# A change to a kernel

A Trainium2 kernel in Tile. Each change is traced through the code before it is run; then its result is given, and at the end why.

## The inputs

From the reference program:

~~~python
D_MODEL = 1024
BATCH = 1
SEQ = 512
DEPTH = 2
HEAD_DIM = 64
BLOCK_Q = 128
NORM_EPS = 1e-6
MLA_HEADS = 8
MLA_Q_RANK = 256
MLA_KV_RANK = 128
MLA_NOPE = 64
MLA_ROPE = 32
MLA_V = 64
ROPE_BASE = 10000.0
DIFF_HEADS = 4
DIFF_QK = 64
DIFF_V = 2 * DIFF_QK
DIL_CONFIGS = ((128, 1), (512, 4), (2048, 16))
DIL_GROUPS = len(DIL_CONFIGS)
DIL_HEADS_PER_GROUP = 4
SB_HEADS = 4
D_FF = 2816
CONV_WIDTH = 3
EVEN_SPLITS = (MLA_Q_RANK, MLA_KV_RANK, MLA_ROPE,
               DIFF_HEADS * 2 * DIFF_QK, DIFF_HEADS * 2 * DIFF_QK, DIFF_HEADS * DIFF_V)
EVEN_IN = sum(EVEN_SPLITS)
EVEN_OUT = MLA_HEADS * MLA_V + DIFF_HEADS * DIFF_V
DIL_QKV = DIL_GROUPS * DIL_HEADS_PER_GROUP * HEAD_DIM
SB_QKV = SB_HEADS * HEAD_DIM
ODD_SPLITS = (DIL_QKV, DIL_QKV, DIL_QKV, SB_QKV, SB_QKV, SB_QKV)
ODD_IN = sum(ODD_SPLITS)
ODD_OUT = DIL_HEADS_PER_GROUP * HEAD_DIM + SB_QKV
N_EVEN = (DEPTH + 1) // 2
N_ODD = DEPTH // 2
kernel_name = "hybrid_mla_diff_dilated_stickbreak_convffn"
def setup_inputs(seed: int = 0) -> dict:
    key = jax.random.key(seed)
    ks = iter(jax.random.split(key, 32))
    def nrm(shape, scale):
        return jax.random.normal(next(ks), shape, jnp.float32) * scale
    def gain(shape):
        return 1.0 + nrm(shape, 0.05)
    D = D_MODEL
    return {
        "x": nrm((BATCH, SEQ, D), 1.0),
        "ev_pre_g": gain((N_EVEN, D)),
        "ev_w_in": nrm((N_EVEN, D, EVEN_IN), D ** -0.5),
        "ev_cq_g": gain((N_EVEN, MLA_Q_RANK)),
        "ev_w_uq": nrm((N_EVEN, MLA_Q_RANK, MLA_HEADS * (MLA_NOPE + MLA_ROPE)), MLA_Q_RANK ** -0.5),
        "ev_ckv_g": gain((N_EVEN, MLA_KV_RANK)),
        "ev_w_ukv": nrm((N_EVEN, MLA_KV_RANK, MLA_HEADS * (MLA_NOPE + MLA_V)), MLA_KV_RANK ** -0.5),
        "ev_lam_q1": nrm((N_EVEN, DIFF_QK), 0.1),
        "ev_lam_k1": nrm((N_EVEN, DIFF_QK), 0.1),
        "ev_lam_q2": nrm((N_EVEN, DIFF_QK), 0.1),
        "ev_lam_k2": nrm((N_EVEN, DIFF_QK), 0.1),
        "ev_subln_g": gain((N_EVEN, DIFF_V)),
        "ev_w_out": nrm((N_EVEN, EVEN_OUT, D), EVEN_OUT ** -0.5),
        "ev_post_g": gain((N_EVEN, D)),
        "od_pre_g": gain((N_ODD, D)),
        "od_w_in": nrm((N_ODD, D, ODD_IN), D ** -0.5),
        "od_w_out": nrm((N_ODD, ODD_OUT, D), ODD_OUT ** -0.5),
        "od_post_g": gain((N_ODD, D)),
        "ffn_pre_g": gain((DEPTH, D)),
        "ffn_w_up": nrm((DEPTH, D, 2 * D_FF), D ** -0.5),
        "ffn_conv_w": nrm((DEPTH, CONV_WIDTH, 2 * D_FF), CONV_WIDTH ** -0.5),
        "ffn_conv_b": nrm((DEPTH, 2 * D_FF), 0.01),
        "ffn_w_down": nrm((DEPTH, D_FF, D), D_FF ** -0.5),
        "ffn_post_g": gain((DEPTH, D)),
    }
def setup_inputs(seed=0):
    import zlib
    import numpy as np
    out = dict(_drawn_inputs(seed))
    spreads = {}
    factors = {'ev_cq_g': 7.048,
     'ev_ckv_g': 3.572,
     'ev_lam_q2': 15.49,
     'ev_lam_k2': 56.303,
     'ffn_conv_b': 4.863,
     'ev_lam_q1': 8.0,
     'ev_lam_k1': 8.0,
     'ev_subln_g': 4.455}
    for name, (base, spread) in spreads.items():
        noise = np.random.default_rng([zlib.crc32(name.encode()), seed]).standard_normal(out[name].shape)
        drawn = base * np.exp(spread * noise) if base else spread * noise
        out[name] = __import__('jax').numpy.asarray(drawn.astype(out[name].dtype))
    for name, factor in factors.items():
        out[name] = (out[name] * factor).astype(out[name].dtype)
    return out
~~~

## The kernel

This version passes the check below. Parts that the changes do not touch are left out, as marked.

~~~python
import math
from contextlib import ExitStack
import numpy as np
import concourse.bass as bass
import concourse.tile as tile
from concourse import mybir
F32 = mybir.dt.float32
F32R = mybir.dt.float32r
BF16 = mybir.dt.bfloat16
AF = mybir.ActivationFunctionType
ALU = mybir.AluOpType
PSUM = bass.MemoryType.PSUM
SYNC = mybir.DependencyInfo(mybir.DependencyClass.Sync, mybir.DependencyReason.DATA)
P = 128
S = 512
D = 1024
NT = S // P
KD = D // P
EPS = 1e-6
# ... lines 20 to 31 left out
class Weights:
# ... lines 33 to 35 left out
        self.raws, self.made, self.pos = [], [], 0
    def load(self):
        src, w = self.units[len(self.raws)]
        raw = self.raw_pool.tile([P, 1024], F32, tag="wraw", name="wraw", bufs=3)
        self.nc.sync.dma_start(raw[:, :w], src)
        self.raws.append(raw)
# ... lines 42 to 55 left out
        return (self.pool.tile([P, 1024], F32R, tag="wh", name="wh"),
                self.pool.tile([P, 1024], F32R, tag="wl", name="wl"))
# ... lines 58 to 63 left out
    def next(self):
        self.ahead(self.pos + self.depth)
        r = self.made[self.pos]
        self.made[self.pos] = None
        self.pos += 1
        return r
def trunk(tc, A, out):
    nc = tc.nc
    PE, ACT, DVE, POOL = nc.tensor, nc.scalar, nc.vector, nc.gpsimd
    with ExitStack() as top:
        cst = top.enter_context(tc.tile_pool(name="cst", bufs=1))
        glob = top.enter_context(tc.tile_pool(name="glob", bufs=1))
        wpool = top.enter_context(tc.tile_pool(name="wpool", bufs=5))
        chp = top.enter_context(tc.tile_pool(name="chp", bufs=2))
        gap = top.enter_context(tc.tile_pool(name="gap", bufs=1))
        GAP = 24
        def spacer(pool, w):
            POOL.memset(pool.tile([P, w], F32, tag="spacer", name="spacer", bufs=1)[:, 0:1], 0.0)
        pp = top.enter_context(tc.tile_pool(name="pp", bufs=1, space=PSUM))
        BANKS = {"a": 3, "s": 2, "t": 1, "o": 1, "n": 1}
        def bank(tag, name, *shape):
            t = pp.tile([P, S], F32, tag=tag, name=name, bufs=BANKS[tag])
            if not shape:
                return t[:]
            n = math.prod(shape)
            names = "abc"[:len(shape)]
            return t[:, :n].rearrange(f"p ({' '.join(names)}) -> p {' '.join(names)}",
                                      **dict(zip(names, shape)))
        dpool = top.enter_context(tc.tile_pool(name="dram", bufs=1, space=bass.MemoryType.DRAM))
        tc_dram = [dpool.tile([S, D], F32, tag=f"spill{n}", name=f"spill{n}") for n in range(2)]
        X = [glob.tile([P, D], F32, tag=f"X{i}", name=f"X{i}") for i in range(NT)]
# ... lines 95 to 97 left out
        epst = cst.tile([P, 4], F32, tag="epst", name="epst")
# ... lines 99 to 105 left out
        for _ in range(WARM):
# ... lines 107 to 129 left out
        W = Weights(nc, wpool, units, 5)
        def gain(name, row):
            g = glob.tile([P, D], F32, tag="gain", name="gain", bufs=2)
# ... lines 133 to 137 left out
        def rstd(ms, more=None, eps=epst):
            n = ms.shape[1]
            v = chp.tile([P, 4], F32, tag="rv", name="rv", bufs=4)
            r = chp.tile([P, 4], F32, tag="rr", name="rr", bufs=4)
            POOL.tensor_tensor(v[:, :n], ms, eps[:, :n], ALU.add)
            if more is not None:
                POOL.tensor_tensor(v[:, :n], v[:, :n], more, ALU.add)
            POOL.tensor_tensor(r[:, :n], v[:, :n], mhalf[:, :n], ALU.pow)
            return r
        def mean_square(src, eps=epst):
            w = src.shape[1]
            junk = chp.tile([P, D], BF16, tag="junk", name="junk", bufs=1)
            ms = chp.tile([P, 1], F32, tag="ms", name="ms", bufs=4)
            ACT.activation(junk[:, :w], src, AF.Square, scale=w ** -0.5, accum_out=ms[:])
# ... lines 152 to 155 left out
        def normalise(i, g, xnT, tags, xn=None):
            r = mean_square(X[i][:])
            if xn is None:
                xn = chp.tile([P, D], F32, tag="s", name="xn")
            for c in (slice(0, S), slice(S, D)):
                DVE.scalar_tensor_tensor(xn[:, c], X[i][:, c], r[:, 0:1], g[:, c], ALU.mult, ALU.mult)
            return turned(i, xnT, tags, xn)
        def turned(i, xnT, tags, xn):
            def turn():
                for n, k0 in enumerate((0, 4)):
                    tp = bank(tags[n], "tp", 4, P)
# ... lines 167 to 171 left out
        def part_of(t, ms, n, a, g, between=None, dve_first=False):
# ... lines 173 to 177 left out
            def product():
                DVE.tensor_tensor(o, a, g[:, c], ALU.mult)
            if dve_first:
                product()
            junk = chp.tile([P, D], BF16, tag="junk", name="junk", bufs=1)
            ACT.activation(junk[:, :S], a, AF.Square, scale=D ** -0.5, accum_out=ms[:, n:n + 1])
# ... lines 184 to 187 left out
        def begin(pool=None, tag="s"):
            return ((pool or chp).tile([P, D], F32, tag=tag, name="t", **({"bufs": 2} if tag in ("z", "sp") else {})),
                    begin_sum())
        def begin_sum():
            return chp.tile([P, 2], F32, tag="ms", name="ms2", bufs=4)
        def residual(i, parts, g, dst=None, at=None):
# ... lines 194 to 199 left out
            if dst is None:
                DVE.scalar_tensor_tensor(X[i][:], t[:], r[:, 0:1], X[i][:], ALU.mult, ALU.add)
                return t
            store(i, t, r, dst)
        def store(i, t, r, dst):
            for q, c in ((nc.sync, slice(0, S)), (nc.scalar if i == 1 else nc.sync, slice(S, D))):
                DVE.scalar_tensor_tensor(t[:, c], t[:, c], r[:, 0:1], X[i][:, c], ALU.mult, ALU.add)
                q.dma_start(dst[i * P:(i + 1) * P, c], t[:, c])
        def mm3(o, lh, ll, rh, rl, first, last, more=False):
            PE.matmul(o, lh, rh, start=first, stop=False, skip_group_check=more)
            PE.matmul(o, lh, rl, start=False, stop=False, skip_group_check=more)
            PE.matmul(o, ll, rh, start=False, stop=last, skip_group_check=more)
# ... lines 212 to 224 left out
        def row_product(acc, terms, first, last, halves=(0, 1)):
            for half in halves:
                c = slice(half * S, half * S + S)
                for n, (lh, ll, wh, wl) in enumerate(terms):
                    mm3(acc[half], lh, ll, wh[:, c], wl[:, c], first and n == 0, last and n == len(terms) - 1)
        def down_weights(layer, sp, g_tile, t2):
# ... lines 231 to 235 left out
            def add(o, a, b):
                DVE.tensor_tensor(o, a, b, ALU.add)
            def raw(pool, tag, k, c=slice(0, 2 * S)):
                r = pool.tile([P, 1024], F32, tag=tag, name="wraw", bufs=3)
                nc.sync.dma_start(r[:, :c.stop - c.start], src[k, :, c])
                return r
            def unit(n):
                if n < 2 * HF:
                    k = n // 2
                    h, l = W.pair()
                    if n % 2 == 0:
# ... lines 247 to 250 left out
                        add(b[:, lo], b[:, hi], a[:, lo])
                        held[k] = b
                        W.split(h, l, a, 1024)
                    else:
# ... lines 255 to 260 left out
                        W.split(h, l, b, 1024)
# ... lines 262 to 264 left out
                if n % 2 == 0:
                    h, l = g_tile() if HF - TAIL <= n // 2 < HF - TAIL + 2 else W.pair()
# ... lines 267 to 270 left out
                    W.split(h, l, c, 1024)
                else:
                    h, l = g_tile()
                    W.split(h, l, held.pop(k), S)
                return h, l
            return unit
        def ffn(layer, xnT, pending, final):
            with ExitStack() as es:
# ... lines 279 to 289 left out
                w4 = [W.next() for _ in range(4)]
                u4 = [bank(tag, "u") for tag in "ssot"]
                for half in (1, 0):
                    t = slice(half * 2 * P, (half + 1) * 2 * P)
                    for k in range(KD):
# ... lines 295 to 297 left out
                        for c in range(4):
                            b = (k % 2) * S + c * P
                            mm3(u4[c][:, t], wh[:, b:b + P], wl[:, b:b + P], xh[:, k, t], xl[:, k, t],
                                k == 0, k == KD - 1)
                early, hold, homes = [], {}, {}
                def home(key):
                    if key not in homes:
                        pool, tag = {"X": (glob, key), "g": (glob, "gain"), "s": (chp, "s"), "x": (glob, "xl")}[key[0]]
# ... lines 306 to 319 left out
                for n, f in enumerate(PAIRED):
                    y = sp.tile([P, 2, S], F32, tag="y", name="y")
                    if n == 2:
                        for i in ORDER:
                            nc.sync.dma_start(spill[i * P:(i + 1) * P, :], X[i][:])
                    for z in range(2):
                        if n < 2:
                            u = u4[2 * n + z]
                        else:
                            u = bank("as"[z], "u")
                            wh, wl = W.next()
                            for k in range(KD):
                                b = slice(k * P, (k + 1) * P)
                                mm3(u, wh[:, b], wl[:, b], xh[:, k], xl[:, k], k == 0, k == KD - 1)
                        c = cw[:, f, z]
                        ACT.activation(y[:, z], u, AF.Identity, bias=c[:, 3:4], scale=c[:, 2:3])
                        DVE.scalar_tensor_tensor(y[:, z, 1:], u[:, :S - 1], c[:, 1:2], y[:, z, 1:],
                                                 ALU.mult, ALU.add)
                        DVE.scalar_tensor_tensor(y[:, z, 2:], u[:, :S - 2], c[:, 0:1], y[:, z, 2:],
                                                 ALU.mult, ALU.add)
                    ACT.activation(y[:, 0], y[:, 0], AF.Silu)
                    v = [y[:, z].rearrange("p (a b) -> p a b", b=P) for z in range(2)]
                    if n % 2 == 0:
                        DVE.tensor_tensor(y[:, 0], y[:, 0], y[:, 1], ALU.mult)
# ... lines 344 to 347 left out
                    p2, q2, s4 = hold[k] = blocks(k)
                    if k in whole:
                        DVE.tensor_tensor(home(whole[k])[:, :S], y[:, 0], y[:, 1], ALU.mult)
                    else:
                        DVE.tensor_tensor(p2, v[0][:, 1::2], v[1][:, 1::2], ALU.mult)
                        DVE.tensor_tensor(q2, v[0][:, 0::2], v[1][:, 0::2], ALU.mult)
                    DVE.tensor_tensor(s1, q1, q2, ALU.add)
                    DVE.tensor_tensor(s2, s1, p1, ALU.subtract)
                    DVE.tensor_tensor(q1, p1, q1, ALU.subtract)
                    DVE.tensor_tensor(s4, s2, p2, ALU.subtract)
                    g = g_tile()
                    split(g[0][:], g[1][:], y1[:].rearrange("p a b -> p (a b)"))
                    early.append(g)
                tags = {"d": "tn", "a": "as", "b": "as", "c": "ao"}
                bk = {(m, s): bank(tags[m][s], "acc") for s in range(2) for m in "dabc"}
                def product(m, s, g, at, w, half, first, last, more=False, part=slice(0, S)):
                    t = slice(at * P, (at + 1) * P)
                    c = slice(half * S + part.start, half * S + part.stop)
                    mm3(bk[m, s][:, part], g[0][:, t], g[1][:, t], w[0][:, c], w[1][:, c], first, last, more)
                later = []
                def split_later():
# ... lines 369 to 376 left out
                    later.append(g)
                for k in range(HF):
                    w1, w2 = W.next(), W.next()
# ... lines 380 to 384 left out
                    if k < 3:
                        ACT.copy(t2[k], w2[0][:, :S].bitcast(F32))
                        DVE.tensor_tensor(t2[k], t2[k], w2[1][:, :S].bitcast(F32), ALU.add)
# ... lines 388 to 390 left out
                for s in range(2):
                    ACT.copy(uu[:, s], bk["d", s])
                    for m in "abc":
                        DVE.tensor_tensor(uu[:, s], uu[:, s], bk[m, s], ALU.add)
# ... lines 395 to 400 left out
                for n in range(HF - TAIL):
                    ws = [W.next(), W.next()]
# ... lines 403 to 411 left out
                    if n == 4:
                        for z in range(2):
                            early_q.append(begin(sp, "y"))
                            part_of(*early_q[z], 1, uu[:, z], g_post)
                    if n == 5:
                        for i in ORDER:
                            X[i] = glob.tile([P, D], F32, tag=f"X{i}", name=f"X{i}")
                            nc.sync.dma_start(X[i][:], spill[i * P:(i + 1) * P, :])
                while len(later) < HF:
                    split_later()
                ws = [[W.next(), W.next()] for _ in range(TAIL)]
                nx = None if final else new_xnT()
                turns = []
                if final:
                    with tc.manual_schedule(engines={DVE.engine, ACT.engine, POOL.engine}):
# ... lines 427 to 444 left out
                        v = chp.tile([P, 4], F32, tag="rv", name="rv", bufs=4)
                        POOL.tensor_tensor(v[:, 0:1], ms[:, 0:1], epst[:, 0:1], ALU.add)
                        store(*second, out)
                        quarters = [t[:, c:c + 256] for c in (S, S + 256)]
                        for n, o in enumerate(quarters):
                            c = slice(n * 256, n * 256 + 256)
                            if n:
                                bk["b", 1] = bank("n", "acc")
                            DVE.tensor_tensor(o, o if n else uu[:, 1, c], bank_done("b", 1, c)[:, c], ALU.subtract)
                            DVE.tensor_tensor_reduce(out=uu[:, 1, c], in0=o, in1=o, scale=1.0 / D, scalar=v[:, n:n + 1],
                                                     op0=ALU.mult, op1=ALU.add, accum_out=v[:, n + 1:n + 2])
                        for n, o in enumerate(quarters):
                            DVE.tensor_tensor(o, o, g_post[:, S + n * 256:S + n * 256 + 256], ALU.mult)
                        r = chp.tile([P, 4], F32, tag="rr", name="rr", bufs=4)
                        POOL.tensor_tensor(r[:, 0:1], v[:, 2:3], mhalf[:, 0:1], ALU.pow)
                        store(1, t, r, out)
                    return None, []
                def close(i, cs, at=None):
                    turns.append(normalise(i, g_next, nx, "tn", residual(i, cs, g_post, None, at)))
# ... lines 464 to 474 left out
        def even():
            with ExitStack() as es:
# ... lines 477 to 479 left out
                dv = ap.tile([P, NT, 512], F32, tag="dv", name="dv")
# ... lines 481 to 483 left out
                rbc = glob.tile([P, D], F32, tag="gain", name="rbc", bufs=2)[:, :S]
# ... lines 485 to 487 left out
                def softmax_negated(ps, table, n):
                    s = sx.tile([P, S], F32, tag="s", name="s", bufs=4)
                    st = sx.tile([P, 4], F32, tag="st", name="st", bufs=6)
                    DVE.tensor_tensor_reduce(out=s[:, :n], in0=ps, in1=table, scale=1.0, scalar=3e38,
                                             op0=ALU.add, op1=ALU.min, accum_out=st[:, 0:1])
                    ACT.activation(s[:, :n], s[:, :n], AF.Exp, bias=st[:, 0:1], scale=-1.0,
                                   accum_out=st[:, 1:2])
# ... lines 495 to 499 left out
                    yield
                    PE.matmul(o, lh, rl, start=False, stop=False)
                    yield
                    PE.matmul(o, ll, rh, start=False, stop=last)
                def diff_qk(h, z):
                    acc = bank("a", "aqk")
                    wh, wl = W.next()
                    for k in range(KD):
                        yield from one_by_one(acc, wh[:, k * P:(k + 1) * P], wl[:, k * P:(k + 1) * P],
                                              xh[:, k], xl[:, k], k == 0, k == KD - 1)
                    if z == 0:
                        DVE.scalar_tensor_tensor(dq[h], acc, -0.125, rbc, ALU.mult, ALU.mult)
                    else:
                        DVE.tensor_tensor(dk[h], acc, rbc, ALU.mult)
                def diff_v(tiles):
                    accs = [bank("a", "av") for _ in tiles]
                    for k in range(KD):
                        wh, wl = wv[k // 2]
                        c = slice((k % 2) * 512, (k % 2 + 1) * 512)
                        for a, i in zip(accs, tiles):
                            if k == 0 and i != tiles[0]:
                                yield
                            t = slice(i * P, (i + 1) * P)
                            yield from one_by_one(a, xh[:, k, t], xl[:, k, t], wh[:, c], wl[:, c], k == 0, k == KD - 1)
                    DVE.tensor_scalar(dv[:, tiles[0]], accs[0], rx[:, 0, tiles[0]:tiles[0] + 1], None, ALU.mult)
                    ACT.activation(dv[:, tiles[1]], accs[1], AF.Copy, scale=rx[:, 0, tiles[1]:tiles[1] + 1])
                class Fill:
                    def __init__(self, *parts):
                        self.parts = list(parts)
                    def __call__(self, n):
                        for _ in range(n):
                            if self.parts and next(self.parts[0], True):
# ... lines 532 to 534 left out
                def cast(w):
                    n = len(w.made)
                    if len(w.raws) == n:
                        w.load()
                    h, l = w.pair()
                    ACT.copy(h[:], w.raws[n][:])
                    return w, h, l
                def rest(w, h, l):
                    n = len(w.made)
                    DVE.tensor_tensor(l[:], w.raws[n][:], h[:].bitcast(F32), ALU.subtract)
                    w.raws[n] = None
                    w.made.append((h, l))
                    if w is not W:
                        wout[n] = w.next()
                everything = {PE.engine, DVE.engine, ACT.engine, POOL.engine}
                alibi, subg, neglam = [], [], []
                def tables():
                    for n in range(2):
                        alibi.append(chp.tile([P, 2, S], F32, tag="s", name="alibi"))
                        nc.scalar.dma_start(alibi[n][:], A["alibi"][:, 2 * n:2 * n + 2])
                    nc.scalar.dma_start(dv[:, 0], A["mla_mask"])
                    t = chp.tile([P, S], F32, tag="junk", name="small", bufs=1)
                    g, lamb, lj = t[:, :P], t[:, P:P + 256].rearrange("p (a b) -> p a b", a=4), t[:, 384:448]
                    nc.scalar.dma_start(g, A["ev_subln_g"][0:1, :].partition_broadcast(P))
                    nc.scalar.dma_start(lamb, A["ev_lam"].partition_broadcast(P))
                    return g, lamb, lj
                def lambdas(g, lamb, lj):
                    v = chp.tile([P, 8], F32, tag="lam", name="lam", bufs=1)
                    for z in range(2):
                        DVE.tensor_tensor_reduce(out=lj, in0=lamb[:, 2 * z], in1=lamb[:, 2 * z + 1], scale=1.0,
                                                 scalar=0.0, op0=ALU.mult, op1=ALU.add, accum_out=v[:, z:z + 1])
                    ACT.activation(v[:, 2:4], v[:, 0:2], AF.Exp)
                    DVE.tensor_tensor(v[:, 4:5], v[:, 3:4], v[:, 2:3], ALU.subtract)
                    DVE.tensor_scalar(v[:, 5:6], v[:, 4:5], -LAM_INIT, None, ALU.add)
                    DVE.tensor_scalar(g, g, 1.0 - LAM_INIT, None, ALU.mult)
                    subg.append(g)
                    neglam.append(v[:, 5:6])
                otoks, dens, d_s, d_pt, d_r, wout = {}, {}, {}, {}, {}, {}
                D_UNITS = [(h, i) for h in range(4) for i in ORDER]
                def d_score(m):
                    h, i = D_UNITS[m]
                    w = (i + 1) * P
                    d_s[m] = [bank("s", "sps") for _ in range(2)]
# ... lines 578 to 587 left out
                def d_combine(m, between=None):
# ... lines 589 to 596 left out
                    DVE.scalar_tensor_tensor(v[:, 1], v[:, 0], st1[:, 1:2], neglam[0], ALU.mult, ALU.mult)
                    DVE.scalar_tensor_tensor(s1[:, :w], s2[:, :w], v[:, 1], s1[:, :w], ALU.mult, ALU.add)
                    d_s[m] = s1
                with ExitStack() as e1:
                    mp = e1.enter_context(tc.tile_pool(name="em", bufs=1, reuse_waits="tile"))
                    mq = [mp.tile([P, S], F32, tag=f"mq{h}", name=f"mq{h}") for h in range(8)]
# ... lines 603 to 606 left out
                    raws, wc, acs = {}, [], [bank(tag, "ac") for tag in "aaao"]
                    def fetch(k):
                        nc.sync.dma_start(mq[k][:], A["xT"][k])
                        if k % 2 == 0:
                            raws[k // 2] = wpool.tile([P, 1024], F32, tag="wraw", name="wraw", bufs=3)
                        c = slice((k % 2) * 416, (k % 2 + 1) * 416)
                        (nc.scalar if k == 0 else nc.sync).dma_start(raws[k // 2][:, c], A["ev_w_c"][k // 2, :, c])
                    def begin_c(k):
                        if k % 2 == 0:
                            wc.append(W.pair())
                        h, l = wc[k // 2]
                        c = slice((k % 2) * 416, (k % 2 + 1) * 416)
                        raw = raws[k // 2][:, c]
                        ACT.activation(xh[:, k], mq[k][:], AF.Copy, scale=gcol[:, k:k + 1])
                        ACT.copy(h[:, c], raw)
                        DVE.scalar_tensor_tensor(xl[:, k], mq[k][:], gcol[:, k:k + 1], xh[:, k].bitcast(F32),
                                                 ALU.mult, ALU.subtract)
                        DVE.tensor_tensor(l[:, c], raw, h[:, c].bitcast(F32), ALU.subtract)
                    def product_c(i, k):
                        t = slice(i * P, (i + 1) * P)
# ... lines 627 to 637 stand in the diff
                        cp = e2.enter_context(tc.tile_pool(name="ec", bufs=1, reuse_waits="tile"))
                        cgain = cp.tile([P, 384], F32, tag="cgain", name="cgain")
                        rtab = cp.tile([P, NT, 2, 32], F32, tag="rtab", name="rtab")
                        qtab = cp.tile([P, 2, S], F32, tag="qtab", name="qtab")
                        cT = [o[:, :3] for o in oM]
                        ctoks = {}
                        def squares_c(i):
                            a = acs[3 - i]
                            e = rx[:, 1, i:i + 1]
                            ctoks[i] = mean_square(a[:, 0:256], e), mean_square(a[:, 256:384], e)
                        def norm_c(i):
                            a = acs[3 - i]
# ... lines 650 to 654 left out
                            for o, c, z, d in ((ra[:, 0], 384, 0, 0), (ra[:, 1, 0:16], 400, 1, 0),
                                               (ra[:, 1, 16:32], 384, 1, 16)):
                                n = o.shape[1]
                                DVE.scalar_tensor_tensor(o, a[:, c:c + n], r, rtab[:, i, z, d:d + n],
                                                         ALU.mult, ALU.mult)
                            DVE.tensor_tensor(ctok[:, 3].rearrange("p (a b) -> p a b", a=4),
                                              ra[:, 0:1].to_broadcast([P, 4, 32]),
                                              ra[:, 1:2].to_broadcast([P, 4, 32]), ALU.add)
                            DVE.scalar_tensor_tensor(cf[:, 0:256], a[:, 0:256], rq[:, 0:1], cgain[:, 0:256],
                                                     ALU.mult, ALU.mult)
                            DVE.scalar_tensor_tensor(cf[:, 256:384], a[:, 256:384], rk[:, 0:1], cgain[:, 256:],
                                                     ALU.mult, ALU.mult)
                            ctoks[i] = ctok
                        def turn_c(i):
                            tp = bank("tn"[i % 2], "tc", 4, P)
                            for k in range(4):
                                PE.transpose(tp[:, k], ctoks[i][:, k], ident[:])
                            t = slice(i * P, (i + 1) * P)
                            split(cT[0][:, :, t], cT[1][:, :, t], tp[:, 0:3])
# ... lines 674 to 680 stand in the diff
                        for i in ORDER:
                            load_x(i)
                        for _ in range(2):
                            W.load()
                        nc.sync.dma_start(qtab[:], A["rope_q"])
                        W.load()
                        with tc.manual_schedule(engines=everything):
                            for k in range(KD):
                                begin_c(k)
                                if k == 1:
                                    nc.scalar.dma_start(ident[:], A["ident"])
                                    nc.scalar.dma_start(rtab[:], A["rope_tok"])
                                if k == 3:
                                    nc.scalar.dma_start(cgain[:, :256], A["ev_cq_g"][0:1, :].partition_broadcast(P))
                                    nc.scalar.dma_start(cgain[:, 256:], A["ev_ckv_g"][0:1, :].partition_broadcast(P))
# ... lines 696 to 765 stand in the diff
                                ACT.copy(he[0:64, :], acc[0:64, :])
                                ACT.copy(ho[64:128, :], acc[64:128, :])
                                i = p2
                                t = slice(i * P, (i + 1) * P)
# ... lines 770 to 776 stand in the diff
                    M = len(M_UNITS)
                    off = (0, 512, 896, 1152, 1280)
                    m_s, pts = {}, {}
                    def m_score(n):
                        p2, i, z = M_UNITS[n]
                        h, w = 2 * p2 + z, (i + 1) * P
                        m_s[n] = bank("s", "sps")
                        PE.matmul(m_s[n][:, :w], mq[h][:, i * P:(i + 1) * P], mk[h][:, :w], start=True, stop=True)
                    def m_softmax(n):
                        p2, i, z = M_UNITS[n]
                        w = (i + 1) * P
                        m_s[n] = softmax_negated(m_s[n][:, :w], dv[:, 0, 384 - i * P:], w)
                    def m_scale(n):
# ... lines 790 to 792 left out
                        DVE.tensor_scalar(s[:, :w], s[:, :w], st[:, 2:3], None, ALU.mult)
                    def m_turn(n):
                        p2, i, z = M_UNITS[n]
                        s, _ = m_s.pop(n)
                        if i == 0:
                            pts[p2, z] = sc.tile([P, 1280], F32, tag="pt", name="pt", bufs=3)
                        tp = bank("tn"[z], "tpp", 4, P)
# ... lines 800 to 802 left out
                    def m_copy(n, tp):
                        p2, i, z = M_UNITS[n]
                        pt = pts[p2, z]
# ... lines 806 to 809 left out
                            o = pt[:, c:c + P] if n == 1 else pt[:, c:c + 2 * d].rearrange(
                                "p (a b) -> p a b", a=2)[:, :, 0:P]
                            t = tp[:, j] if n == 1 else tp[:, j:j + 2]
                            if z:
                                ACT.copy(o, t)
                            else:
                                DVE.tensor_copy(o, t)
                    def m_values(p2):
                        o = bank("o", "o")
                        for j in range(NT):
                            for y in range(2):
                                h = 2 * p2 + y
                                PE.matmul(o[y * 64:(y + 1) * 64, j * P:], mv[:, j, h * 64:(h + 1) * 64],
                                          pts[p2, y][:, off[j]:off[j + 1]], start=(j == 0), stop=(j == NT - 1))
                        return o
                    wv = [W.next() for _ in range(4)]
                    assert len(W.made) == 9
                    made = {9: 10, 27: 11, 30: 12}
                    begun = None
                    qk = [diff_qk(h, z) for h in range(1, 4) for z in range(2)]
                    fill = Fill(diff_v((3, 2)), qk[0], diff_v((1, 0)), *qk[1:])
                    o = None
                    with tc.manual_schedule(engines=everything):
                        for n in range(M + 2):
                            if n + 6 in made:
                                while len(W.raws) < made[n + 6]:
                                    W.load()
                            m = n - M
                            if n == 4:
                                lambdas(*small)
                            if n == 0:
                                m_score(0)
# ... lines 842 to 863 left out
                            if begun:
                                rest(*begun)
                                begun = None
                            if n in made:
                                begun = cast(W)
                        o = m_values(3)
                sc = es.enter_context(tc.tile_pool(name="esd", bufs=1, reuse_waits="tile"))
# ... lines 871 to 879 left out
                def pair():
                    if len(W2.made) < 2:
                        return make()
                    return [ap.tile([P, D], F32R, tag=f"dqk{n}", name="wo") for n in range(2)]
                W2.pair = pair
                def d_turn(m):
                    h, i = D_UNITS[m]
                    s = d_s.pop(m)
                    tp = bank("t", "tpp", 4, P)
# ... lines 889 to 896 left out
                def d_value(m):
# ... lines 898 to 901 left out
                    o = bank("o", "o", P)
                    for j in range(i + 1):
                        PE.matmul(o[:], pt[:, j], dv[:, j, h * P:(h + 1) * P], start=(j == 0), stop=(j == i))
                    return o
                def d_out(m, o):
                    h, i = D_UNITS[m]
                    v, otok = dens[h][:, :, i:i + 1], otoks[h]
                    DVE.tensor_scalar(otok[:, i], o[:], v[:, 2], None, ALU.mult)
                    jk = sc.tile([P, P], BF16, tag="jk", name="jk")
                    ACT.activation(jk[:], otok[:, i], AF.Square, scale=P ** -0.5, accum_out=v[:, 3])
                    d_r[m] = rstd(v[:, 3])
                def d_norm(m):
                    h, i = D_UNITS[m]
                    o = otoks[h][:, i]
                    DVE.scalar_tensor_tensor(o, o, d_r.pop(m)[:, 0:1], subg[0], ALU.mult, ALU.mult)
                def d_finish(h):
                    tp = bank("n" if h < 2 else "t", "tpo", NT, P)
# ... lines 919 to 921 left out
                def normed(i, r, t):
                    for c in (slice(0, S), slice(S, D)):
                        DVE.scalar_tensor_tensor(t[:, c], X[i][:, c], r[:, 0:1], g_next[:, c], ALU.mult, ALU.mult)
                BANK = {3: "aa", 2: "an", 1: "ss", 0: "aa"}
                accs = {}
                def project(i, half, part):
                    q = slice(i * P, (i + 1) * P)
                    c = slice(half * S, half * S + S)
                    if i not in accs:
                        accs[i] = [bank(tag, "ao") for tag in BANK[i]]
                    o = (oM, oD)[part]
                    for k in range(4):
                        if 4 * part + k not in wout:
                            wout[4 * part + k] = W.next()
                        wh, wl = wout[4 * part + k]
                        a = (accs[i][half], o[0][:, k, q], o[1][:, k, q], wh[:, c], wl[:, c])
                        if part:
                            mm3(*a, False, k == 3)
# ... lines 940 to 944 left out
                made = dict(zip((2, 3, 4, 5, 7, 8, 9, 11, 13, 15, 17), (W, W, W, W2, W2, W2, W, W, W, W, W)))
                loads = list(made.values())
                quota = [16] + [12] * 8 + [9, 8, 8, 9, 12, 8, 5, 4, 9]
                norms, turns = [], []
                with tc.manual_schedule(engines=everything):
                    for _ in range(2):
                        loads.pop(0).load()
                    split(oM[0][:, 3], oM[1][:, 3], o)
                    for m in range(2, N + 4):
# ... lines 954 to 965 left out
                        if begun:
                            rest(*begun)
                            begun = None
# ... lines 969 to 979 left out
                        if m in made:
                            begun = cast(made[m])
                            if loads:
                                loads.pop(0).load()
                    for n, i in enumerate(ORDER):
                        t, ms = begin() if n < 2 else (ap.tile([P, D], F32, tag=f"dqk{n}", name="t"), begin_sum())
                        for half in range(2):
# ... lines 987 to 989 left out
                            if half == 0:
# ... lines 991 to 993 left out
                                if n:
                                    j, tj = norms.pop()
                                    rj = mean_square(X[j][:])
# ... lines 997 to 1000 left out
                        DVE.scalar_tensor_tensor(X[i][:], t[:], r[:, 0:1], X[i][:], ALU.mult, ALU.add)
                        norms.append((i, t))
                        if n == 0:
                            nx = new_xnT()
                        turns.append(turned(i, nx, "to" if n < 2 else "na", t))
                    r = mean_square(X[i][:])
                W.depth = 5
# ... lines 1008 to 1011 left out
        def odd(xnT, pending):
            xh, xl = xnT
            with ExitStack() as es:
# ... lines 1015 to 1024 left out
                on = ap.tile([P, NT, 4, 66], F32, tag="on", name="on")
# ... lines 1026 to 1035 left out
                def proj_T(dst, scale, permuted, on_act):
                    acc = bank("a", "apt")
                    wh, wl = W.next()
                    for k in range(KD):
                        mm3(acc[:], wh[:, k * P:(k + 1) * P], wl[:, k * P:(k + 1) * P],
                            xh[:, k], xl[:, k], k == 0, k == KD - 1)
                    src, d = acc[:], dst[:]
# ... lines 1043 to 1045 left out
                    if on_act:
                        ACT.activation(d, src, AF.Copy, scale=scale)
                    else:
                        DVE.tensor_scalar(d, src, scale, None, ALU.mult)
                def proj_V(dst):
                    ws = [W.next() for _ in range(2)]
                    def tile_V(i):
                        t = slice(i * P, (i + 1) * P)
                        a = bank("a", "apv")
                        for k in range(KD):
                            wh, wl = ws[k // 4]
                            c = slice((k % 4) * 256, (k % 4 + 1) * 256)
                            mm3(a[:, :256], xh[:, k, t], xl[:, k, t], wh[:, c], wl[:, c], k == 0, k == KD - 1)
# ... lines 1059 to 1063 left out
                ws = [W.next() for _ in range(4)]
                for i in ORDER:
                    t = slice(i * P, (i + 1) * P)
                    a = bank("a", "av12")
                    for k in range(KD):
# ... lines 1069 to 1072 left out
                        mm3(a[:], xh[:, k, t], xl[:, k, t], wh[:, c], wl[:, c], k == 0, k == KD - 1)
# ... lines 1074 to 1085 left out
                def sb_scores(u):
                    zs = [sb.tile([P, 1280], F32, tag="z", name="z", bufs=2) for _ in range(2)]
                    for n, (j0, o0, o1) in enumerate(spans):
                        zp = [bank(t, "zp") for t in ("ss", "nt", "ss")[n]]
# ... lines 1090 to 1094 left out
                        for y in range(2):
                            for j in (j0,) if j0 < 2 else (2, 3):
                                DVE.tensor_tensor(zs[y][:, off[j]:off[j + 1]], zp[y][:, off[j] - o0:off[j + 1] - o0],
                                                  smask[:, :S - j * P], ALU.add)
                    sps = []
                    for z in zs:
# ... lines 1101 to 1103 left out
                        sps.append(sp)
# ... lines 1105 to 1108 left out
                def sb_weights(z, sp):
# ... lines 1110 to 1112 left out
                    for j0, o0, o1 in spans:
                        zp = bank("ssn"[j0], "cp")
# ... lines 1115 to 1122 left out
                        DVE.tensor_tensor(z[:, o0:o1], z[:, o0:o1], zp[:, :o1 - o0], ALU.add)
# ... lines 1124 to 1132 left out
                for u in range(2):
                    zs = sb_scores(u)
                    for _ in range(2):
# ... lines 1136 to 1142 left out
                    o = bank("o", "osb")
                    sb_values(u, [z for z, _ in zs], o)
                    split(oS[0][:, u], oS[1][:, u], o)
                o12 = {}
                def score12(hp, rp):
                    def f(_):
                        zp = [bank("s", "z12", 2, 2, P) for _ in range(2)]
# ... lines 1150 to 1159 left out
                        for y in range(2):
                            h = 2 * hp + y
                            for rr in range(2):
                                r = 2 * rp + rr
                                for g in range(2):
                                    DVE.tensor_tensor_reduce(
                                        out=s[:, y, rr, g], in0=zp[y][:, rr, g], in1=tab12[:, g, h], scale=1.0,
                                        scalar=(3e38 if g == 0 else nm[:, y, rr:rr + 1]), op0=ALU.add, op1=ALU.min,
                                        accum_out=(nm[:, y, rr:rr + 1] if g == 0 else ob[:, r, h, 65:66]))
                                ACT.activation(s[:, y, rr], s[:, y, rr], AF.Exp, bias=ob[:, r, h, 65:66], scale=-1.0,
                                               accum_out=ob[:, r, h, 64:65])
                        return s
                    return f
                def turn12(hp, rp):
                    def f(s):
                        pt = sb.tile([P, 2, 2, 2, P], F32, tag="sp", name="pt12", bufs=2)
                        for y in range(2):
                            tp = bank("tn"[y], "t12", 2, 2, P)
# ... lines 1178 to 1186 left out
                def value12(hp, rp):
                    def f(pt):
                        if rp == 0:
                            o12[hp] = bank("o", "o12", 2, 4, 64)
# ... lines 1191 to 1214 left out
                def score0(i):
                    def f(_):
# ... lines 1217 to 1224 left out
                        for u in range(2):
                            for hh in range(2):
# ... lines 1227 to 1231 left out
                                ACT.activation(s[:, h, :w], s[:, h, :w], AF.Exp, bias=nm, scale=-1.0,
                                               accum_out=st0[:, 0, i, h:h + 1])
# ... lines 1234 to 1298 left out
                with tc.manual_schedule(engines={PE.engine, DVE.engine, ACT.engine, POOL.engine}):
                    for n, i in enumerate(ORDER):
                        q = slice(i * P, (i + 1) * P)
                        acc = [bank("as"[i % 2], "ao") for _ in range(2)]
# ... lines 1303 to 1329 left out
def layout(inputs):
# ... lines 1331 to 1346 left out
    uq = a["ev_w_uq"][0].reshape(256, 8, 96)
# ... lines 1348 to 1350 left out
    uq = np.where((np.arange(8) % 2 == 0)[None, :, None], even, odd)
# ... lines 1352 to 1366 left out
        tiles = np.stack([cols(u[:, :FF], P), cols(u[:, FF:], P)], 1)
# ... lines 1368 to 1414 left out
~~~

## The check

Each version is built for the chip and then run in the instruction-level simulator with its race detector on. The run must end, and the outputs must be finite and agree with the reference within bounds. A version can fail by a data race, a semaphore race, a deadlock, NaN or inf, wrong values, a read of memory that it has not written, or a refusal by the build. The simulator fills memory that was never written with NaN and refuses most reads of bytes that still belong to an earlier tile. Tile gives a tile its slot at its first write; tiles of one tag take their slots in the order in which the code first writes them, while other ready work may be reordered; a deadlock over slots is found when the kernel is built. The race detector takes semaphore waits and drains, with what follows from them, as order. Queue order serves between TensorE's matmuls and transposes, except in the row-tile case below; on another engine it does not order a compute instruction's write after an earlier compute instruction's read, whatever the distance. It also counts as data races, when nothing orders them, two engines on one PSUM bank and 32-partition quadrant, reads included; two matmuls from different row tiles of one tiling mode into one bank and quadrant; and two Pool instructions in which different Q7 cores both read or both write the same 16 partitions, the cores being counted from each operand's start partition. A wait on an engine's compute instruction covers its earlier compute instructions. Most reads of SBUF or PSUM bytes last written under another tensor's name are refused, padding included.

## Change 1, to the kernel above

~~~diff
--- before.py
+++ after.py
@@ -627,11 +627,16 @@
                         h, l = wc[k // 2]
                         c = slice((k % 2) * 416, (k % 2 + 1) * 416)
                         mm3(acs[3 - i][:, :416], xh[:, k, t], xl[:, k, t], h[:, c], l[:, c], k == 0, k == KD - 1)
-                    def square_x(i):
-                        junk = chp.tile([P, D], BF16, tag="junk", name="junk", bufs=1)
+                    def square_x(i, on_act):
                         r = [rx[:, n, i:i + 1] for n in range(3)]
-                        ACT.activation(junk[:], X[i][:], AF.Square, scale=D ** -0.5, accum_out=r[2])
-                        POOL.tensor_tensor(r[1], r[2], epst[:, :1], ALU.add)
+                        if on_act:
+                            junk = chp.tile([P, D], BF16, tag="junk", name="junk", bufs=1)
+                            ACT.activation(junk[:], X[i][:], AF.Square, scale=D ** -0.5, accum_out=r[2])
+                            POOL.tensor_tensor(r[1], r[2], epst[:, :1], ALU.add)
+                        else:
+                            DVE.tensor_tensor_reduce(out=dv[:, 2:4].rearrange("p a b -> p (a b)"), in0=X[i][:],
+                                                     in1=X[i][:], scale=1.0 / D, scalar=EPS, op0=ALU.mult,
+                                                     op1=ALU.add, accum_out=r[1])
                         POOL.tensor_tensor(r[0], r[1], mhalf[:, :1], ALU.pow)
                         POOL.tensor_tensor(r[1], r[1], epst[:, :1], ALU.mult)
                     with ExitStack() as e2:
@@ -674,7 +679,7 @@
                             ACT.copy(mk[0][64:128, t], tp[64:128, 3])
                             ACT.copy(mk[1][0:64, t], tp[0:64, 3])
                         W.depth = 1
-                        ones = dv[:, 2, :P]
+                        ones = dv[:, 1, :P]
                         POOL.memset(ones, 1.0)
                         for k in range(KD):
                             fetch(k)
@@ -696,70 +701,77 @@
                                 if k < SPREAD:
                                     for i in ORDER:
                                         product_c(i, k)
-                            square_x(3)
-                            square_x(2)
+                            square_x(3, True)
+                            square_x(2, False)
                             def last_c(i):
                                 for k in range(SPREAD, KD):
                                     product_c(i, k)
+                            def uq_product(p2, z):
+                                h = 2 * p2 + z
+                                acc = bank("a", "auq")
+                                for k in range(2):
+                                    mm3(acc[:], uq[k][0][:, h * P:(h + 1) * P], uq[k][1][:, h * P:(h + 1) * P],
+                                        ch[:, k], cl[:, k], k == 0, k == 1)
+                                DVE.tensor_tensor(mq[h][:], acc[:], qtab[:, z], ALU.mult)
                             last_c(3)
                             squares_c(3)
-                            square_x(1)
+                            square_x(1, True)
                             norm_c(3)
                             last_c(2)
                             squares_c(2)
-                            square_x(0)
+                            square_x(0, False)
+                            begun = cast(W)
                             norm_c(2)
                             last_c(1)
-                            begun = cast(W)
                             squares_c(1)
+                            turn_c(3)
                             rest(*begun)
-                            turn_c(3)
+                            W.load()
                             last_c(0)
                             norm_c(1)
                             squares_c(0)
+                            begun = cast(W)
                             turn_c(2)
                             dq0, dk0 = [Fill(diff_qk(0, z)) for z in range(2)]
                             dq0(8)
                             norm_c(0)
+                            turn_c(1)
+                            dq0(8)
+                            rest(*begun)
+                            W.load()
+                            turn_c(0)
+                            dq0(7)
                             begun = cast(W)
-                            dq0(4)
-                            turn_c(1)
-                            rest(*begun)
-                            dq0(6)
-                            turn_c(0)
-                            dq0(5)
-                            dk0(4)
-                            rest(*cast(W))
-                            dk0(4)
-                            dk0(4)
+                            dk0(8)
                             rows = bank("s", "rows", NT, P)
                             for i in ORDER:
                                 d = dv[:, 3, i * P:(i + 1) * P]
                                 DVE.tensor_scalar(d, ident[:], rx[:, 0, i:i + 1], None, ALU.mult)
                                 PE.matmul(rows[:, i], ones, d, start=True, stop=True)
                             ACT.copy(rbc, rows.rearrange("p a b -> p (a b)"))
-                            rest(*cast(W))
-                            dk0(6)
-                            rest(*cast(W))
-                            dk0(5)
+                            rest(*begun)
+                            W.load()
+                            begun = cast(W)
+                            dk0(8)
                             dq0.end()
+                            rest(*begun)
+                            W.load()
+                            begun = cast(W)
                             dk0.end()
+                            rest(*begun)
+                            W.load()
+                            small = tables()
+                            ch, cl = cT
                             uq = [W.next() for _ in range(2)]
                             kvh, kvl = W.next()
-                            small = tables()
-                            ch, cl = cT
                             for p2 in range(4):
                                 he, ho = mk[2 * p2], mk[2 * p2 + 1]
+                                begun = cast(W)
                                 if p2:
                                     DVE.tensor_copy(he[64:128, :], mk[0][64:128, :])
                                     DVE.tensor_copy(ho[0:64, :], mk[1][0:64, :])
-                                for z in range(2):
-                                    h = 2 * p2 + z
-                                    acc = bank("a", "auq")
-                                    for k in range(2):
-                                        mm3(acc[:], uq[k][0][:, h * P:(h + 1) * P], uq[k][1][:, h * P:(h + 1) * P],
-                                            ch[:, k], cl[:, k], k == 0, k == 1)
-                                    DVE.tensor_tensor(mq[h][:], acc[:], qtab[:, z], ALU.mult)
+                                uq_product(p2, 0)
+                                uq_product(p2, 1)
                                 acc = bank("a", "auk")
                                 mm3(acc[:], kvh[:, p2 * P:(p2 + 1) * P], kvl[:, p2 * P:(p2 + 1) * P],
                                     ch[:, 2], cl[:, 2], True, True)
@@ -770,7 +782,9 @@
                                 acc = bank("a", "auv")
                                 mm3(acc[:], ch[:, 2, t], cl[:, 2, t], kvh[:, 512:], kvl[:, 512:], True, True)
                                 ACT.copy(mv[:, i], acc[:])
-                                rest(*cast(W))
+                                rest(*begun)
+                                if p2 < 2:
+                                    W.load()
                             begun = None
                     sc = e1.enter_context(tc.tile_pool(name="esc", bufs=1, reuse_waits="tile"))
                     M_UNITS = [(p2, i, z) for p2 in range(4) for i in range(NT) for z in range(2)]
~~~

### Trace

**Step 1. Hunks in order.**
- `square_x(i, on_act)`: the True branch is the former one. The False branch has VectorE square and sum `X[i]` into `r[1]`, with scratch output in `dv[:, 2:4]`.
- `ones` moves from `dv[:, 2, :P]` to `dv[:, 1, :P]`.
- The call list: tiles 2 and 0 go to VectorE; `uq_product` is factored out; `cast`, `rest` and `turn_c` move; `W.load()` is added after each `rest`; Fill counts change; `tables()` moves ahead of the `uq` reads. Tags touched: `wraw` (3 slots), `wh`/`wl` (5 slots), PSUM `a` (3 banks), `s`, `t`, `n`, and chp `junk`.
- The p2 loop: `begun = cast(W)` moves from the end of the body to its start. `rest(*begun)` stays at the end, with `W.load()` for p2 < 2.

**Step 2. Does the VectorE branch compute the same statistic?** Elsewhere `scalar=3e38` with `op1=ALU.min` shows that `scalar` seeds the accumulator. So `r[1] = EPS + sum(x*x)/D`, which is what ScalarE followed by the Pool add produced. Pool then forms `r[0]` by pow and multiplies `r[1]` by `epst`, unchanged. `rx[:, 2]` is not written for tiles 2 and 0; no printed line outside `square_x` reads it. The operands are fp32 SBUF tiles over all 128 partitions, so both inputs start in one quadrant, which avoids the hang condition on the Trainium skill's page "VectorE: DVE Perf Modes". Values agree.

**Step 3. Does the scratch overwrite anything live in `dv`?** `dv[:, 2:4]` is 2 x 512 = 1024 fp32, matching `X[i]`. With the old place, `ones` in row 2 would have been destroyed; row 1 is outside the scratch. `d = dv[:, 3, ...]` is written after both scratch writes, in VectorE code order. Row 0 gets the mask in `tables()`, still after them. `diff_v` rewrites the rows later. The move of `ones` closes this.

**Step 4. Is `rx[:, 1, i]` written before `squares_c(i)` reads it?** The calls run square_x(3), square_x(2), squares_c(3), square_x(1), squares_c(2), square_x(0), squares_c(1), squares_c(0). Each precedes its reader, and Tile makes the semaphores from the accesses.

**Step 5. `turn_c` and banks.** norm and turn run norm 3, norm 2, turn 3, norm 1, turn 2, norm 0, turn 1, turn 0, the same sequence as before, so `ctok` lifetimes keep their order. `acs[0]`, `acs[1]` and `acs[2]` hold the three `a` banks. dq0 takes the bank of tile 3 after norm_c(3), dk0 that of tile 2 after norm_c(2). Nothing stops there.

**Step 6. Unit count and raw slots.** Casts before the loop: unit 0 (after square_x(0)), unit 1 (after squares_c(0)), unit 2 (before dk0), units 3 and 4 (around `dk0.end()`). dq0's `W.next()` takes 0, dk0's takes 1, `uq` takes 2 and 3, `kvh, kvl` takes 4. The loop casts 5, 6, 7 and 8, so nine are made and the assertion holds. Raws 0 to 2 are loaded ahead; each added load follows a `rest` that frees a raw, so at most three are live. After p2 = 1 raws number 10, which satisfies `made = {9: 10, ...}`. The body of `ahead` is left out; with depth 1 the printed calls ask only for units already made. Fill: dq0 gets 8 + 8 + 7 = 23 as before (8 + 4 + 6 + 5), and both `end()` calls follow the write of `rbc`.

**Step 7. `wh` slots before the loop.** `wpool` has `bufs=5`, and `pair` gives `tag="wh"` without its own count. The four `wc` pairs plus unit 0 fill five. Unit 1 is cast after `last_c(0)`, so every reader of `wc` is earlier in code. Units 1 to 4 take those four slots. At loop entry units 0 and 1 are finished (dq0 and dk0 ended); 2, 3 and 4 are live.

**Step 8. Loop by hand.**
- p2 = 0: the cast of unit 5 takes unit 0's slot.
- p2 = 1: the cast of unit 6 takes unit 1's slot.
- Now 2, 3, 4, 5 and 6 are live. Units 5 and 6 are `wv[0]` and `wv[1]`, read only by the later `diff_v`.
- p2 = 2: the cast of unit 7 needs a sixth slot. The earliest to free is `uq[0]` or `uq[1]`, last read by `uq_product(3, 1)`.

So at the start of p2 = 2 the line `ACT.copy(h[:], w.raws[n][:])` waits for TensorE to finish `uq_product(3, 1)`. Can TensorE get there?

**Step 9. Following TensorE while ScalarE is stopped.** `with tc.manual_schedule(engines=everything)` covers PE, DVE, ACT and POOL, so each keeps code order. In p2 = 2 TensorE fills four `a` banks in turn:
- `uq_product(2, 0)` and `(2, 1)`: emptied by VectorE into `mq[h]`, before `rest`.
- `auk`: emptied by `ACT.copy(he[0:64, :], acc[0:64, :])` and its partner, which now follow the stopped cast.
- `auv`: emptied by `ACT.copy(mv[:, i], acc[:])`, also behind the cast.

Two of three banks stay held. In p2 = 3 `uq_product(3, 0)` takes the third. Its reader is VectorE's multiply into `mq[6]`, but VectorE stands first at the p2 = 2 `rest(*begun)`, whose subtract reads `h` of unit 7, not yet cast. So that bank is not emptied, `uq_product(3, 1)` has no bank, `uq[0]` and `uq[1]` are not released, and the cast never starts. The circle is closed: ScalarE cast 7, `uq` slot, TensorE `uq_product(3, 1)`, `a` bank, ScalarE or VectorE.

**Step 10. Why does the earlier order not close the same circle?** There `rest(*cast(W))` for unit 7 stood after `ACT.copy(mv[:, i], acc[:])`. `auk` and `auv` of p2 = 2 were already emptied, and `mq[4]`, `mq[5]` too, so both p2 = 3 products found banks and released `uq` without further help from ScalarE or VectorE. Unit 8 then used the other `uq` slot. The count of five thus agrees with the passing code, and the moved cast alone removes the slack.

**Step 11. Remaining places.** `tables()` writes the `junk` slot after the last `mean_square` of this part, and its `dv[:, 0]` meets no earlier reader. `rows`, on tag `s`, is unchanged. Nothing else turns up. An override of `W.pair` in left-out lines cannot be ruled out, but only `W2.pair` is reassigned in the printed ones.

**Step 12. Weighing.** The arithmetic, scratch space and raw counts hold. The one fault is the wait over `wh` slots and `a` banks at p2 = 2. It follows on every schedule, because the four engines keep code order. The forecast is a deadlock over slots, found at the build.

Verdict before the run: it deadlocks (chance of passing: 6 in 100).

### Result

The version deadlocked.

~~~text
DeadlockException: Deadlock detected!
Tile gain_1378 (needed by I-1379, InstDMACopy from kernel.py::133) is waiting for a slot of tag 'gain' (without tag= or offset=, a tile's tag is its name) of pool 'glob' (bufs=2); all of that tag's slots are held by gain_1376, rbc_113.
Tile wh_632 (needed by I-634, InstTensorCopy from kernel.py::540) is waiting for a slot of tag 'wh' (without tag= or offset=, a tile's tag is its name) of pool 'wpool' (bufs=5); all of that tag's slots are held by wh_500, wh_525, wh_541, wh_564, wh_597.
Tile wraw_1072 (needed by I-1073, InstDMACopy from kernel.py::40) is waiting for a slot of tag 'wraw' (without tag= or offset=, a tile's tag is its name) of pool 'wpool' (bufs=3); all of that tag's slots are held by wraw_554, wraw_595, wraw_630.
Tile auq_678 (needed by I-679, InstMatmult from kernel.py::209) is waiting for a slot of tag 'a' of pool 'pp' (bufs=3); all of that tag's slots are held by auk_653, auq_670, auv_659.
If the tiles on a line above must be live at the same time, raise bufs= for their tag or give some of them another tag.
  line 1425, in kernel: with tile.TileContext(nc) as tc:
~~~

## Trying a fix

Steps 8 and 9 found it: wh_632 is unit 7, wh_500 to wh_597 are units 2 to 6, and auk_653, auv_659 and auq_670 block auq_678. Units 7 and 8 must be cast after the loop body's ScalarE copies; units 5 and 6 may stay early.

~~~diff
--- before.py
+++ after.py
@@ -767,5 +767,6 @@
                             for p2 in range(4):
                                 he, ho = mk[2 * p2], mk[2 * p2 + 1]
-                                begun = cast(W)
+                                if p2 < 2:
+                                    begun = cast(W)
                                 if p2:
                                     DVE.tensor_copy(he[64:128, :], mk[0][64:128, :])
@@ -783,4 +784,6 @@
                                 mm3(acc[:], ch[:, 2, t], cl[:, 2, t], kvh[:, 512:], kvl[:, 512:], True, True)
                                 ACT.copy(mv[:, i], acc[:])
+                                if p2 >= 2:
+                                    begun = cast(W)
                                 rest(*begun)
                                 if p2 < 2:
~~~

At p2 = 2 all four `a` banks in turn are emptied before cast 7 waits, so TensorE can run both products of p2 = 3 and release `uq` for units 7 and 8. Slot and raw counts stay the same: nine units, ten raws. The message shows the earlier, reordered part getting through its allocation. What remains is a race or a wrong value that the build failure hid, and left-out lines; neither looks likely. Chance of passing: 88 in 100.

The patched version passed the check.

The run confirms that the patch cures the fault: the build finds slots for units 7 and 8, and the check passes, though not on a chip. It gives up the early cast of both. "Units 7 and 8 must be cast" late is too strong: with 7 late, 8 could likely open p2 = 3, and 7 itself could likely stand between the `auk` copies and the copy into `mv`, since two of the three banks would still come free. "All four `a` banks" should read four fills of three banks; the same holds for the wording "four `a` banks in turn" in step 9.

## Why change 1 failed

The deciding rule comes from the code and the result: under `manual_schedule(engines=everything)` each engine keeps code order, and a tile's first write waits until its tag has a free slot. A cast must therefore not stand ahead of work that its slot's last reader needs. Before the change the cast stood after `ACT.copy(mv[:, i], acc[:])`, so the banks could be emptied before ScalarE waited.

On a chip. The build stops while the instructions are being ordered, so no program exists and nothing reaches a chip.

The trace in hindsight. Steps 8 and 9 decided it and hold: five live pairs, a sixth needed at p2 = 2, and the circle through `uq_product(3, 1)`. Step 6's recount of 10 raws (3 ahead, 5 before the loop, 2 in it) fits the held `wraw` tiles.

Steps 6 and 11 left open the hidden `ahead` and a possible override of `W.pair`; the result settles that neither supplied another slot. No second fault showed. The patched version keeps the VectorE square branch and the moved `ones`, and passed, which supports steps 2 and 3 for the simulator.

To carry over. When a cast into a rotating weight slot is moved earlier under a fixed engine order, find the last reader of the slot it will take, and check that this reader needs nothing, be it data or the emptying of a PSUM bank, that now stands behind the cast on ScalarE or behind work on another engine that waits for the cast, as `rest` does on VectorE.
